# A change to a kernel

A Trainium2 kernel in raw Bass. Each change is traced through the code before it is run; then its result is given, and at the end why.

## The inputs

From the reference program:

~~~python
D_MODEL = 1024
BATCH = 1
SEQ = 256
DEPTH = 1
GRID_W = 64
CTX_LEN = 256
N_MOD = 6
EPS = 1e-6
MLA_HEADS = 4
MLA_Q_RANK = 256
MLA_KV_RANK = 128
MLA_NOPE = 128
MLA_ROPE = 64
MLA_V = 128
MLA_QK = MLA_NOPE + MLA_ROPE
ROPE_AXIS = MLA_ROPE // 2
ROPE_BASE = 10000.0
Q_BLOCK = 128
ML_HEADS = 4
ML_QK = 64
ML_V = 128
ML_CHUNK = 64
CONV_W = 3
FGATE_BIAS_LO = 3.0
FGATE_BIAS_HI = 6.0
MLA_COLS = MLA_Q_RANK + MLA_KV_RANK + MLA_ROPE
ML_COLS = 2 * ML_HEADS * ML_QK + 2 * ML_HEADS * ML_V + 4 * ML_HEADS
IN_COLS = MLA_COLS + ML_COLS
MIX_WIDTH = MLA_HEADS * MLA_V + ML_HEADS * ML_V
PEER_HEADS = 8
N_KEYS = 128
N_EXPERTS = N_KEYS * N_KEYS
PEER_DK = 256
PEER_DKH = PEER_DK // 2
PEER_TOPK = 16
PEER_BLOCK = 128
DEPTH_2 = 2
HEAD_DIM = 64
N_ATTN_HEADS = 8
ATTN_WIDTH = N_ATTN_HEADS * HEAD_DIM
DILATED_PATTERNS = ((128, 1), (512, 4), (2048, 16))
ROPE_THETA = 10000.0
NEG_INF = -1e30
N_DELTA_HEADS = 4
DELTA_DK = 128
DELTA_DV = 128
DELTA_K_WIDTH = N_DELTA_HEADS * DELTA_DK
def setup_inputs(seed=0):
    out = dict(first_inputs(seed))
    for name, value in second_inputs(seed + 1).items():
        if name != "x":
            out[name + "_2"] = value
    return out
def setup_inputs(seed=0):
    import zlib
    import numpy as np
    out = dict(_drawn_inputs(seed))
    spreads = {}
    factors = {'g_norm1': 8.0,
     'g_cq': 8.0,
     'g_ckv': 8.0,
     'g_qn': 8.0,
     'g_kn': 8.0,
     'b_igate': 64.0,
     'g_mlstm': 51.064,
     'g_norm2': 22.992,
     'ffn_conv_b_2': 26.751,
     'dn_norm_w_2': 8.0,
     'norm_pre_mix_2': 4.618,
     'norm_post_mix_2': 7.254,
     'norm_pre_ffn_2': 5.313,
     'norm_post_ffn_2': 7.549}
    for name, (base, spread) in spreads.items():
        noise = np.random.default_rng([zlib.crc32(name.encode()), seed]).standard_normal(out[name].shape)
        drawn = base * np.exp(spread * noise) if base else spread * noise
        out[name] = __import__('jax').numpy.asarray(drawn.astype(out[name].dtype))
    for name, factor in factors.items():
        out[name] = (out[name] * factor).astype(out[name].dtype)
    return out
~~~

## The kernel

This version passes the check below. Parts that the changes do not touch are left out, as marked.

~~~python
from contextlib import ExitStack
import numpy as np
import concourse.bass as bass
from concourse import mybir
F32 = mybir.dt.float32
U32 = mybir.dt.uint32
ALU = mybir.AluOpType
ACT = mybir.ActivationFunctionType
AX = mybir.AxisListType
P = 128
D = 1024
KT = D // P
SEQ, CTX = 256, 256
ALL = SEQ + CTX
# ... lines 15 to 22 left out
DEPTH = 2
# ... lines 24 to 30 left out
WSLOTS = 4
WCOLS = 520
SLOT = KT * WCOLS
IDENT = 0
# ... lines 35 to 42 left out
NCONST = ROPE2 + 4 * AD
BASE = NCONST
def constants():
# ... lines 46 to 62 left out
    count = np.zeros((SEQ, SEQ))
# ... lines 64 to 68 left out
    half = ROPE // 4
# ... lines 70 to 78 left out
    for at, table in ((ROPE1, cos), (ROPE1 + 2 * ROPE, sin), (ROPE2, cos2), (ROPE2 + 2 * AD, sin2)):
# ... lines 80 to 90 left out
def program(nc, a, out):
    with ExitStack() as ctx:
        sems = {}
        def sem(name):
            if name not in sems:
                sems[name] = ctx.enter_context(nc.semaphore(name))
            return sems[name]
        X = ctx.enter_context(nc.sbuf_tensor("residual", [P, 2, D], F32))
        XT = ctx.enter_context(nc.sbuf_tensor("activations_T", [P, KT * ALL], F32))
# ... lines 100 to 103 left out
        AR = ctx.enter_context(nc.sbuf_tensor("arena", [P, AR_N], F32))
        PS = ctx.enter_context(nc.psum_tensor("psum", [P, 8, 512], F32))
        def v(at, *dims, of=AR, parts=P):
            n = int(np.prod(dims))
            assert at + n <= of.shape[-1], (at, dims)
            ap = of[0:parts, at:at + n]
            names = "abcd"[:len(dims)]
            if len(dims) == 1:
                return ap
            return ap.rearrange(f"p ({' '.join(names)}) -> p {' '.join(names)}", **dict(zip(names[1:], dims[1:])))
# ... lines 114 to 119 left out
        ident = v(IDENT, P)
# ... lines 121 to 155 left out
        QROT = v(BASE, 2, 2, 2 * ROPE)
        KROT = v(R4, 4, 2, 2 * ROPE)
# ... lines 158 to 202 left out
        XTP = v(0, KT, SEQ, of=XT)
# ... lines 204 to 210 left out
        CV = v(BASE + 6144, 12, SEQ)
# ... lines 212 to 215 left out
        C0 = BASE + 12288
        QKR = v(C0, 2, 2, 512)
        RTMP = v(C0 + 2048, 2, 512)
        TI = v(C0, 8, P)
        TU = v(C0 + 1024, 8, P)
# ... lines 221 to 232 left out
        MO = v(C0, 2, D)
        YSQ = v(C0 + 3072, D)
        YG = v(C0, 4, 2, SEQ)
        GU = [v(C0 + 3072, 2, SEQ), v(C0 + 3584, 2, SEQ), v(C0 + 7424, 2, SEQ), v(3072, 2, SEQ, of=XT)]
        GU += [v(C0 + 11264 + 512 * n, 2, SEQ) for n in range(3)] + [v(C0 + 4096 + 512 * n, 2, SEQ) for n in range(4)]
        MON = v(C0 + 6144, 2, D)
        BAC = v(C0 + 12800, SEQ)
        TB = [v(at_, 3, 4, 2 * P) for at_ in (BASE + 2048, C0 + 8192)]
# ... lines 241 to 246 stand in the diff
        COUT = v(BASE + 8192, 2, D)
        CQ1, CQ5, OU2 = v(C0 + 2048, 512), v(C0 + 2560, 512), v(2560, 512, of=XT)
        def wo2(L, b):
            n = b % OSLOTS
            if n < 3:
                return v(BASE + 6144 + 2 * D * n, 2, D)
# ... lines 253 to 262 left out
        CW2 = small(DEPTH, 12, 4)
        FW2 = small(DEPTH, 2 * DFF // P, 3)
        FB2 = small(DEPTH, 2 * DFF // P)
        AB2 = small(DEPTH, 8)
# ... lines 267 to 269 left out
        AE, GT, BT, GC, ST1, ST2 = small(4), *(small(2, 4) for _ in range(5))
# ... lines 271 to 292 left out
        def slot8(n, width):
            return RING[:, n % WSLOTS, 0:KT * width].rearrange("p (k n) -> p k n", k=KT)
# ... lines 295 to 317 left out
        for half in range(2):
# ... lines 319 to 323 left out
        PAIRS = AH // 2
        ATT_STEPS = PAIRS + 2
        WIN2 = [(0, 512), (512, 1024), (1024, 1536), (3072, 3592), (1536, 2048), (2048, 2560), (2560, 3072)]
        for L in range(DEPTH):
# ... lines 328 to 338 left out
        SLOTS = [0, 1, 2, 3] + [0, 1, 2, 3, 2, 0, 3, 1, 2, 0, 1, 2, 3, 1, 2, 3, 0] + [1, 2]
        for L in range(DEPTH):
            SLOTS += [(s + L) % WSLOTS for s in [3, 0, 1, 2, 3, 0, 1, 3, 0] + [(1 + b) % WSLOTS for b in range(FBLK)]]
        VECTOR = {4: 6, 5: 7, 6: 8, 7: 11, 8: 12, 11: 14, 10: 15}
        TURN = {b: j + 1 for j, b in enumerate(VECTOR)}
        ON_PE = [n for n in range(len(loads)) if n not in VECTOR.values()]
        previous = {n: max(k for k in range(n) if SLOTS[k] == SLOTS[n]) for n in range(WSLOTS, len(loads))}
        landed, count = [], [0] * WSLOTS
# ... lines 347 to 350 left out
        at = {}
# ... lines 352 to 354 left out
        d_full, d_free, a_full, a_free = sem("d_full"), sem("d_free"), sem("a_full"), sem("a_free")
        block = ctx.enter_context(nc.Block())
        @block.tensor
        def _(pe):
            mm, turn = nc.tensor.matmul, nc.tensor.transpose
            c = {"d": 0, "a": 0, "w": 0}
            def bank_d():
                c["d"] += 1
                if c["d"] > 4:
                    pe.wait_ge(d_free, c["d"] - 4)
                return PS[:, (c["d"] - 1) % 4, :]
# ... lines 366 to 370 left out
            def weights(width=None):
                n = ON_PE[c["w"]]
                c["w"] += 1
                pe.wait_ge(sem(f"w_in{SLOTS[n]}"), landed[n])
                return RING[:, SLOTS[n], :] if width is None else slot8(SLOTS[n], width)
            def was_read(ring, back=0):
                last_read[ON_PE[c["w"] - 1 - back]] = (ring, c[ring])
            LE, NGT, GE, NLT = (tri[:, n, :] for n in range(4))
            ONE, NONE = ones[:, 0, :], ones[:, 1, :]
# ... lines 380 to 559 left out
            sums = [[[(1, NONE), (0, NGT)], [(1, NGT)], [(2, LE)], [(2, ONE), (3, LE)]],
# ... lines 561 to 700 left out
            h2_back(0, bank_d, sem("h2_back"))
# ... lines 702 to 718 left out
            def transposed(m, i, count):
                pe.wait_ge(sem("hn2_ready"), count)
# ... lines 721 to 727 left out
            def first_tile():
# ... lines 729 to 733 left out
                pe.wait_ge(a_free, first["turned"] - 2)
# ... lines 735 to 741 left out
            for i in range(2):
                o0, o1 = bank_d(), bank_d()
                for m in range(PICKS):
# ... lines 745 to 752 left out
                    last = n == max(k for k in summed if k // PICKS == i)
                    pe.wait_ge(sem("diag"), j + 1)
                    pe.wait_ge(sem(f"v_row{n % NV}"), 16 * (n // NV + 1))
# ... lines 756 to 765 stand in the diff
                        if i == 1 and k == 4:
                            pe.wait_ge(a_free, m["qkt"])
                            attend()
                        ins = mm(o, XTP[:, k, i * P:(i + 1) * P], w[:, k, :], start=k == 0, stop=k == KT - 1)
# ... lines 770 to 772 left out
                else:
                    qk = first["qk"] + [slot8(SLOTS[ON_PE[c["w"]]], 512)]
# ... lines 775 to 783 left out
                for i in range(2) if L else (1,):
                    pe.wait_ge(a_free, m["turned"])
                    for b in range(2):
                        o = bank_d()
                        for k in range(KT):
                            if i == 0 and b == 1 and k == 5:
                                pe.wait_ge(sem("out_copied"), 2 * L)
                                pe.wait_ge(sem("out_sums"), 4 * L - 2)
                                transposed(m, 1, 4 * L + 2)
                            ins = mm(o, XTP[:, k, i * P:(i + 1) * P], qk[b][:, k, :], start=k == 0, stop=k == KT - 1)
# ... lines 794 to 799 stand in the diff
                    if h < PAIRS:
                        banks = [bank_d(), bank_d()]
                        for i in range(2):
                            for e in range(2):
                                ins = mm(banks[e][:, i * P:(1 + 2 * i) * P], QKT2[e * AD:(e + 1) * AD, 0, h, i * P:(i + 1) * P],
                                         QKT2[e * AD:(e + 1) * AD, 1, h, 0:(i + 1) * P], start=True, stop=True)
                                if i == 1:
                                    ins.then_inc(d_full, 1)
                    if 1 <= h <= PAIRS:
                        pe.wait_ge(sem("at_p"), PAIRS * L + h)
                        for e in range(2):
                            o = bank_a()
                            for s in range(3):
                                ins = turn(o[:, s * P:(s + 1) * P], ETMP[:, (h - 1) % 2, e, s, :], ident)
                            ins.then_inc(a_full, 1)
                        turned.append(c["a"])
                    if h >= 2:
                        h -= 2
                        pe.wait_ge(a_free, turned[h])
                        o = bank_a()
                        both = o.rearrange("p (e i q) -> p e i q", e=2, i=2)
                        for i in range(2):
                            for s in range(i + 1):
# ... lines 823 to 828 stand in the diff
                    pe.wait_ge(sem("rot2"), 2 * L + wh + 1)
                    for g in range(2):
                        o = bank_a()
                        for q in range(4):
                            f, i = 2 * g + q // 2, q % 2
                            ins = turn(o[:, q * P:(q + 1) * P], QKR[:, wh, i, f * P:(f + 1) * P], ident)
                        ins.then_inc(a_full, 1)
                m["qkt"] = c["a"]
# ... lines 837 to 845 left out
                def rates():
                    pe.wait_ge(sem("four_ready"), 1)
                    pe.wait_ge(a_free, m["ba_groups"])
                    o = bank_a()
                    for i in range(2):
                        ins = mm(o[:, i * 8:i * 8 + 8], BAC[:, i * P:(i + 1) * P], FOUR, start=True, stop=True)
                    ins.then_inc(a_full, 1)
                    m["ba"] = c["a"]
                def decays_summed():
                    pe.wait_ge(sem("g_ready"), L + 1)
                    o = bank_d()
                    mm(o[:, 0:4], tri[:, 1, :], GT[:, 0, :], start=True, stop=True)
                    mm(o[:, 4:8], tri[:, 0, :], GT[:, 1, :], start=True, stop=True).then_inc(d_full, 1)
                    m["gc"] = c["d"]
                def decays_spread():
                    pe.wait_ge(d_free, m["gc"])
                    for g in range(2):
                        o = bank_d()
                        for q in range(4):
                            h, i = 2 * g + q // 2, q % 2
                            ins = turn(o[:, q * P:(q + 1) * P], GC[:, i, h:h + 1].to_broadcast([P, P]), ident)
                        ins.then_inc(d_full, 1)
# ... lines 868 to 888 stand in the diff
                    for i in range(2):
                        o = bank_a()
                        for h in range(DH):
                            ins = turn(o[:, h * P:(h + 1) * P], CV[:, wh * 4 + h, i * P:(i + 1) * P], ident)
                        ins.then_inc(a_full, 1)
                        m["tq"].append(c["a"])
# ... lines 895 to 940 left out
                pe.wait_ge(sem("t_init"), L + 1)
# ... lines 942 to 1051 left out
                            transposed(m, 0, 4 * L + 3)
                        ins = second_tile(b, k)
                    ins.then_inc(d_full, 1)
                was_read("d", 1)
# ... lines 1056 to 1067 stand in the diff
                        o2 = [bank_d(), bank_d()]
                        for i in range(2):
                            if i == 1:
                                transposed(m, 1, 4 * L + 4)
                            pe.wait_ge(a_free, m["turned"])
# ... lines 1073 to 1083 left out
                    if b:
                        made = 4 * fast_block(L, b)
                        t1, t2, t4 = (TB[b % 2][:, n, :, :] for n in range(3))
                        o = bank_d()
                        products(o, 0, 0, 0, w, XTP[:, 0:4, 0:P])
                        products(o, 1, 4, 0, w, XTP[:, 4:8, 0:P]).then_inc(d_full, 1)
                        m["fast"][b] = c["d"]
                        o = bank_d()
                        pe.wait_ge(sem("a_sums"), L + 1)
                        products(o, 0, 4, 256, w, ASUM[3])
                        pe.wait_ge(sem("w_sums"), made + 1)
                        products(o, 1, 0, 0, t1, ASUM[0]).then_inc(d_full, 1)
# ... lines 1096 to 1098 left out
                        products(o, 1, 0, 256, w, ASUM[2]).then_inc(d_full, 1)
                        o = bank_d()
                        pe.wait_ge(sem("w_sums"), made + 4)
                        products(o, 0, 0, 0, t4, XTP[:, 4:8, P:2 * P]).then_inc(d_full, 1)
# ... lines 1103 to 1155 left out
        def _(sp):
            def load(n):
# ... lines 1158 to 1160 left out
                for dst, src in loads[n](SLOTS[n]):
                    sp.dma_start(dst, src).then_inc(sem(f"w_in{SLOTS[n]}"), 16)
# ... lines 1163 to 1169 left out
            ba = a["b_ada"]
            sp.dma_start(BROW[:, :], ba[:, 0:2 * D].to_broadcast([2, 2 * D])).then_inc(sem("brow_in"), 16)
# ... lines 1172 to 1174 left out
            sp.dma_start(ident, a["consts"][:, IDENT:IDENT + P]).then_inc(sem("ident_in"), 16)
            first_load(3)
            sp.dma_start(WIN0[:, :, 448:464], cols(a["w_in"][0], 1984, 2000)).then_inc(sem("win0_in"), 16)
            sp.dma_start(WIN0[:, :, 0:448], cols(a["w_in"][0], 0, 448)).then_inc(sem("win0_in"), 16)
# ... lines 1179 to 1183 left out
            sp.dma_start(CW2[:, :, :, :], a["conv2"].rearrange("p (l f j) -> p l f j", l=DEPTH, j=4)).then_inc(sem("small_in"), 16)
# ... lines 1185 to 1187 left out
            sp.dma_start(AB2[:, :, :], a["decay"].to_broadcast([P, 16]).rearrange("p (l n) -> p l n", l=DEPTH)).then_inc(sem("small_in"), 16)
# ... lines 1189 to 1191 left out
            for dst, piece in ((MODB[:, 0, :], 2), (MODB[:, 1, :], 3), (MODB[:, 2, :], 4), (MODB[:, 3, :], 5)):
                sp.dma_start(dst, ba[:, piece * D:(piece + 1) * D].to_broadcast([P, D])).then_inc(sem("modb_in"), 16)
            for n in range(8, len(loads)):
                if n == at["layers"]:
                    sp.wait_ge(sem("u_used"), AHEAD - 24)
                if n == at["layers"] + 1:
                    sp.wait_ge(sem("u_used"), 2 * PICKS - 3)
                    for h in range(2):
                        sp.dma_start(slot8(SLOTS[n], 512)[:, 4 * h:4 * h + 4, :], cols(a["w_in_2"][0], 512, 1024)[:, 4 * h:4 * h + 4, :]).then_inc(sem(f"keys_half{h}"), 16)
# ... lines 1201 to 1207 left out
        def _(pool):
            nc.gpsimd.memset(HALF[:, :], -0.5).then_inc(sem("half"), 1)
            pool.wait_ge(sem("half"), 1)
            norm = iter(range(1, 100))
            def rsqrt(n, lo=0):
                pool.wait_ge(sem("ms_ready"), next(norm))
# ... lines 1214 to 1306 left out
        def _(act):
            af = nc.scalar.activation
            c = {"a": 0}
            def full():
                c["a"] += 1
                act.wait_ge(a_full, c["a"])
                return PS[:, 4 + (c["a"] - 1) % 4, :]
# ... lines 1314 to 1358 left out
            for f in range(4):
                n = at["ml_qk"][f]
                act.wait_ge(d_full, n)
                act.mul(qkf[f], PS[:, (n - 1) % 4, 0:SEQ if f < 2 else ALL], CONVW[:, f, 1:2]).then_inc(sem("centre_tap"), 1)
# ... lines 1363 to 1472 left out
            for b in range(2):
                n = at["out1"] - 1 + b
                act.wait_ge(d_full, n)
                act.copy(MIX1[:, b, :], PS[:, (n - 1) % 4, :]).then_inc(d_free, 1)
            coming = {2: lambda: queries(0, 1), 7: lambda: scores(0, 1), 24: lambda: queries(0, 2), 31: lambda: scores(0, 2),
                      38: lambda: h2_turned(1), 46: lambda: queries(0, 3), 54: lambda: scores(0, 3), 12: lambda: pick_exp(1), 29: lambda: pick_exp(2)}
            def turned(i):
                for h in range(2):
                    o = full()
                    act.copy(XTP[:, 4 * h:4 * h + 4, i * P:(i + 1) * P], o.rearrange("p (k t) -> p k t", k=4)).then_inc(a_free, 1)
            for n in range(2 * PICKS):
# ... lines 1484 to 1518 left out
                act.mul(DIAG[:, j % ND, :], ident, PICKW[:, i, m:m + 1]).then_inc(sem("diag"), 1)
            for L in range(DEPTH):
                m = at["L"][L]
                def x_squares(i, count):
                    act.wait_ge(sem("x_ready"), count)
# ... lines 1524 to 1536 left out
                def attend():
                    h = next(step)
                    if 1 <= h <= PAIRS:
                        for e in range(2):
                            o = full()
                            act.copy(EPT[:, (h - 1) % 2, e, :, :], o[:, 0:3 * P].rearrange("p (s q) -> p s q", s=3)).then_inc(a_free, 1)
                    if h >= 2:
                        o = full()
                        for e in range(2):
                            ins = act.copy(MIX2[e * AD:(e + 1) * AD, h - 2, :], o[e * AD:(e + 1) * AD, e * SEQ:(e + 1) * SEQ])
                        ins.then_inc(a_free, 1)
                    if h < PAIRS:
                        act.wait_ge(sem("at_max"), PAIRS * L + h + 1)
                        for e in range(2):
                            for i in range(2):
                                n = 4 * h + 2 * e + i
                                t = ETMP[:, h % 2, e, i:1 + 2 * i, :]
                                ins = af(t, t, ACT.Exp, bias=MX[:, n:n + 1], accum_out=SM[:, n:n + 1])
                        ins.then_inc(sem("at_exp"), 1)
                attend()
                values(1)
                o = full()
# ... lines 1559 to 1592 stand in the diff
                        act.copy(TQ[:, wh, i, :], o).then_inc(a_free, 1)
                def z_columns(i):
# ... lines 1595 to 1600 stand in the diff
                squares([(v(C0 + 3072, P), TQ[:, 0, i, h * P:(h + 1) * P], i * 4 + h) for i in range(2) for h in range(DH)])
                z_columns(0)
                columns_turned(2)
# ... lines 1604 to 1614 left out
                def heads_of(T, half, width):
                    o = full()
                    act.copy(T[:, 4 * half:4 * half + 4, :], o[:, 0:4 * width].rearrange("p (h j) -> p h j", h=4)).then_inc(a_free, 1)
# ... lines 1618 to 1661 left out
                for b in range(FBLK):
                    if b:
                        first = m["fast"][b]
                        act.wait_ge(d_full, first)
                        act.copy(CP1, PS[:, (first - 1) % 4, 0:2 * P].rearrange("p (g t) -> p g t", g=2)).then_inc(sem("fast_copy"), 1)
                        act.wait_ge(d_full, first + 1)
                        act.copy(CP5, PS[:, first % 4, 2 * P:4 * P].rearrange("p (g t) -> p g t", g=2)).then_inc(sem("fast_copy"), 1)
# ... lines 1669 to 1690 left out
                act.copy(CQ1, PS[:, 4 + m["acc"] % 4, :]).then_inc(sem("out_copied"), 1)
                out_squares(0, 0, 1)
                act.wait_ge(sem("acc_full"), 4 * L + 4)
                act.copy(CQ5, PS[:, 4 + (m["acc"] + 3) % 4, :]).then_inc(sem("out_copied"), 1)
# ... lines 1695 to 1707 left out
        def _(dve):
            tt, ts, stt, ttr = nc.vector.tensor_tensor, nc.vector.tensor_scalar, nc.vector.scalar_tensor_tensor, nc.vector.tensor_tensor_reduce
            copy = nc.vector.tensor_copy
            c = {"d": 0, "norm": 0}
            def full():
                c["d"] += 1
                dve.wait_ge(d_full, c["d"])
                return PS[:, (c["d"] - 1) % 4, :]
# ... lines 1716 to 1724 left out
            def bcast(ap, at_, shape):
                return ap.unsqueeze(at_).to_broadcast(shape)
# ... lines 1727 to 1731 left out
            def weighted(b):
                n = VECTOR[b]
                dve.wait_ge(sem(f"w_in{SLOTS[n]}"), landed[n])
# ... lines 1735 to 1747 left out
            def all_of(steps):
                for _ in steps:
                    pass
# ... lines 1751 to 1783 left out
            tt(FOUR, FOUR, ident[:, 120:128], ALU.add).then_inc(sem("four_ready"), 1)
# ... lines 1785 to 1833 left out
            for n in range(4):
# ... lines 1835 to 1845 left out
                turned = (QROT if n < 2 else KROT)[:, n, :, :].rearrange("p b (a e) -> p b a e", a=2)
# ... lines 1847 to 1911 left out
            for n, (i, hp) in enumerate(BATCHES):
# ... lines 1913 to 1956 left out
                if n == 2:
# ... lines 1958 to 1972 left out
                    stt(MS[:, 0:1], SS[:, 17:18], 1.0 / D, MS[:, 0:1], ALU.mult, ALU.add).then_inc(sem("ms_ready"), 1)
# ... lines 1974 to 1994 left out
            def search(k):
# ... lines 1996 to 2030 left out
                tt(gw, BEST[:, 0:n, :], BEST[:, 0:n, 0:1].to_broadcast([P, n, TOPK]), ALU.subtract).then_inc(sem("best_ready"), 1)
            def pick_softmax(k):
# ... lines 2033 to 2040 left out
                tt(gw, gw, bcast(SUM2[:, 0:n], 2, [P, n, TOPK]), ALU.mult).then_inc(sem("g_pick"), 1)
# ... lines 2042 to 2047 left out
            def post_norm(i, weighted_by_gain):
# ... lines 2049 to 2052 left out
                stt(MS[:, i:i + 1], SS[:, 17 + 2 * i:18 + 2 * i], 1.0 / D, MS[:, i:i + 1], ALU.mult, ALU.add).then_inc(sem("ms_ready"), 1)
# ... lines 2054 to 2056 left out
                stt(X[:, i, :], MON[:, i, :], RS[:, i:i + 1], X[:, i, :], ALU.mult, ALU.add).then_inc(sem("x_ready"), 1)
# ... lines 2058 to 2068 left out
            def add_row(n):
# ... lines 2070 to 2076 left out
                else:
                    stt(ACC, row, w, ACC, ALU.mult, ALU.add).then_inc(sem("v_added"), 1)
# ... lines 2079 to 2156 left out
            for L in range(DEPTH):
                m = at["L"][L]
                if L == 0:
# ... lines 2160 to 2166 stand in the diff
                        q = QKR[:, wh, i, :]
                        sin = rope2[:, 1, i, :].rearrange("p (f e) -> p f e", f=2)
                        for f in range(2):
                            tt(r[:, :, f, :], o[:, :, 1 - f, :], bcast(sin[:, f, :], 1, [P, AH, AD // 2]), ALU.mult)
                        tt(q.rearrange("p (h e) -> p h e", h=AH), o.rearrange("p h f e -> p h (f e)"), bcast(rope2[:, 0, i, :], 1, [P, AH, AD]), ALU.mult).then_inc(d_free, 1)
# ... lines 2172 to 2176 left out
                def probabilities():
                    h = next(early, None)
                    if h is not None:
                        n = 4 * h
                        dve.wait_ge(sem("at_exp"), PAIRS * L + h + 1)
                        nc.vector.reciprocal(RC[:, n:n + 4], SM[:, n:n + 4])
                        dve.drain()
                        for e in range(2):
                            for i in range(2):
                                t = ETMP[:, h % 2, e, i:1 + 2 * i, :]
                                ins = ts(t, t, RC[:, n + 2 * e + i:n + 2 * e + i + 1], None, ALU.mult)
                        ins.then_inc(sem("at_p"), 1)
                def attend():
                    h = next(step)
                    if h < PAIRS:
                        n = 4 * h
                        for e in range(2):
                            o = full()
                            for i in range(2):
                                seg, m = slice(i * P, (1 + 2 * i) * P), n + 2 * e + i
                                ins = ttr(out=ETMP[:, h % 2, e, i:1 + 2 * i, :].rearrange("p s q -> p (s q)"), in0=o[:, seg], in1=v(DILM + i * P, (i + 1) * P),
                                          scale=float(AD) ** -0.5, scalar=-3e38, op0=ALU.add, op1=ALU.max, accum_out=MN[:, m:m + 1])
                            ins.then_inc(d_free, 1)
                        dve.drain()
# ... lines 2201 to 2241 stand in the diff
                    o = full()
                    copy(MO1[:, i, b * 512:(b + 1) * 512], o).then_inc(d_free, 1)
                for i in range(2):
                    dve.wait_ge(a_free, m["tq"][2 + i])
                    for h in range(DH):
                        e = TQ[:, 1, i, h * P:(h + 1) * P]
                        n = i * 4 + h
                        ttr(out=v(C0 + 4096 + n * P, P), in0=e, in1=e, scale=1.0, scalar=0.0, op0=ALU.mult, op1=ALU.add, accum_out=SS[:, 8 + n:9 + n])
# ... lines 2250 to 2286 left out
                for half in range(2):
                    tt(AM[:, 0, 4 * half:4 * half + 4, :], AT[:, half, :, :], bcast(level[:, 0, :], 1, [P, DH, P]), ALU.mult).then_inc(sem("am_first"), 1)
                for half in range(2):
                    tt(AM[:, 1, 4 * half:4 * half + 4, :], AT[:, half, :, :], bcast(level[:, 1, :], 1, [P, DH, P]), ALU.mult).then_inc(sem("am_second"), 1)
                projected()
                dve.drain()
                for lv in range(7):
# ... lines 2294 to 2298 left out
                    for half in range(2):
                        s = slice(4 * half, 4 * half + 4)
                        if lv == 0:
                            o = full()
                            tt(TU[:, s, :], TU[:, s, :], AM[:, 0, s, :], ALU.subtract)
                            tt(TI[:, s, :], TI[:, s, :], o.rearrange("p (h j) -> p h j", h=4), ALU.subtract).then_inc(d_free, 1)
# ... lines 2305 to 2311 left out
                        else:
                            corner = TU[0:64, s, 64:P]
                            tt(corner, corner, o[0:64, 0:256].rearrange("p (h j) -> p h j", h=4), ALU.subtract).then_inc(d_free, 1)
# ... lines 2315 to 2326 left out
                for e in pairs:
                    o = full()
                    tt(TQ[:, 2, 1, e], TQ[:, 2, 1, e], o[:, 0:2 * P], ALU.subtract).then_inc(d_free, 1)
# ... lines 2330 to 2348 left out
                def mixed_tile1():
                    for b in range(2):
                        e = slice(b * 512, (b + 1) * 512)
                        tt(MON[:, 1, e], full(), NW[:, 1, e], ALU.mult).then_inc(d_free, 1)
                post_norm(0, mixed_tile0)
# ... lines 2354 to 2368 stand in the diff
                    o = full()
                    dve.wait_ge(sem("fast_copy"), copied + 1)
                    dve.drain()
                    tt(CB[:, :, 0, 0:P], o[:, 2 * P:4 * P].rearrange(part, g=2), CP1, ALU.add).then_inc(d_free, 1)
                    o = full()
                    dve.wait_ge(sem("fast_copy"), copied + 2)
                    tt(CP35, o[:, 0:2 * P].rearrange(part, g=2), CP5, ALU.add).then_inc(d_free, 1)
# ... lines 2376 to 2378 left out
                    tt(CU3, o[:, 2 * P:4 * P].rearrange(part, g=2), CU2, ALU.add).then_inc(d_free, 1)
# ... lines 2380 to 2383 left out
                    tt(CB[:, :, 0, P:SEQ], CU3, o[:, 0:2 * P].rearrange(part, g=2), ALU.subtract).then_inc(d_free, 1)
                    dve.drain().then_inc(sem("fast_sums"), 1)
                def weight_sums(b):
                    n = ON_PE[at["ffn_w"][L] + b]
                    w = slot8(SLOTS[n], 512)
                    t1, t2, t4 = (TB[b % 2][:, j, :, :] for j in range(3))
                    b11, b12, b21, b22 = (w[:, k:k + 4, f:f + 256] for k in (0, 4) for f in (0, 256))
                    dve.wait_ge(sem(f"w_in{SLOTS[n]}"), landed[n])
                    if b >= 3:
                        dve.wait_ge(d_full, m["fast"][b - 2] + 3)
                    tt(t1, b12, b11, ALU.subtract).then_inc(sem("w_sums"), 1)
                    dve.drain()
                    tt(b12, b22, b12, ALU.subtract).then_inc(sem("w_sums"), 1)
                    tt(t2, b22, t1, ALU.subtract).then_inc(sem("w_sums"), 1)
                    dve.drain()
                    tt(t4, t2, b21, ALU.subtract).then_inc(sem("w_sums"), 1)
                def out_weight_sums(b):
                    w, (t1, t2), t4 = wo2(L, b), (OT12[b % 2][:, n, :] for n in range(2)), OT4[b % 4]
                    b11, b12, b21, b22 = (w[:, g, h:h + 512] for g in range(2) for h in (0, 512))
# ... lines 2403 to 2410 left out
                    tt(t4, t2, b21, ALU.subtract).then_inc(sem("ow_sums"), 1)
                def out_row_sums(b):
                    s1, s2, s4 = (OS[b % 2][:, n, :] for n in range(3))
                    a11, a21, a12, a22 = (GU[b][:, g, i * P:(i + 1) * P] for g in range(2) for i in range(2))
# ... lines 2415 to 2419 left out
                    tt(s4, a12, s2, ALU.subtract).then_inc(sem("oa_sums"), 1)
# ... lines 2421 to 2465 left out
                u2, u3, c12 = OU2, COUT[:, 1, 0:512], COUT[:, 0, 512:1024]
# ... lines 2467 to 2469 left out
                tt(COUT[:, 0, 0:512], PS[:, 4 + (m["acc"] + 1) % 4, :], CQ1, ALU.add).then_inc(sem("out_sums"), 1)
# ... lines 2471 to 2477 left out
                tt(c12, full(), c12, ALU.add).then_inc(d_free, 1)
# ... lines 2479 to 2485 left out
                tt(u3, u3, full(), ALU.subtract).then_inc(d_free, 1)
# ... lines 2487 to 2524 left out
~~~

## The check

Each version is built for the chip and then run in the instruction-level simulator with its race detector on. The run must end, and the outputs must be finite and agree with the reference within bounds. A version can fail by a data race, a semaphore race, a deadlock, NaN or inf, wrong values, a read of memory that it has not written, or a refusal by the build. The simulator fills memory that was never written with NaN and refuses most reads of bytes that still belong to an earlier tile. The race detector takes semaphore waits and drains, with what follows from them, as order. Queue order serves between TensorE's matmuls and transposes, except in the row-tile case below; on another engine it does not order a compute instruction's write after an earlier compute instruction's read, whatever the distance. It also counts as data races, when nothing orders them, two engines on one PSUM bank and 32-partition quadrant, reads included; two matmuls from different row tiles of one tiling mode into one bank and quadrant; and two Pool instructions in which different Q7 cores both read or both write the same 16 partitions, the cores being counted from each operand's start partition. A wait on an engine's compute instruction covers its earlier compute instructions. Most reads of SBUF or PSUM bytes last written under another tensor's name are refused, padding included.

## Change 1, to the kernel above

~~~diff
--- before.py
+++ after.py
@@ -241,6 +241,10 @@
         ASUM = [v(BASE + 5120, 4, P), v(BASE + 5632, 4, P), v(2048, 4, P, of=XT), v(2560, 4, P, of=XT)]
         CB = v(C0 + 2048, 2, 2, SEQ)
         CP1, CP5, CP35, CU2, CU3 = (v(C0 + 6144 + 256 * n, 2, P) for n in range(5))
+        ASUM2 = [v(BASE + 3072, 4, P), v(BASE + 3584, 4, P), v(2048, 4, P, of=XT), v(2560, 4, P, of=XT)]
+        CVT = [v(at_, 3, 4, 2 * P) for at_ in (BASE + 9216, C0, BASE + 9216)]
+        CVB = [v(at_, 2, 2, SEQ) for at_ in (C0 + 6656, C0 + 5120, C0 + 6656)]
+        VP1, VP5, VP35, VU2, VU3 = (v(C0 + 11264 + 256 * n, 2, P) for n in range(5))
         OT12 = [v(C0 + 8192 + 1024 * n, 2, 512) for n in range(2)]
         OT4 = [v(at_, 512) for at_ in (C0 + 10240, BASE + 2048, BASE + 2560, BASE + 3072)]
         OS = [v(BASE + 3584 + 512 * n, 3, P) for n in range(2)]
@@ -756,10 +760,16 @@
                     mm(o0, DIAG[:, j % ND, :], VROWS[n % NV][:, 0:512], start=m == 0, stop=last)
                     mm(o1, DIAG[:, j % ND, :], VROWS[n % NV][:, 512:1024], start=m == 0, stop=last).then_inc(sem("v_used"), 1)
                 pe.drain().then_inc(d_full, 3 if i else 2)
-            at["L"], at["ffn_w"] = [], []
+            at["L"], at["ffn_w"], at["mix_w"] = [], [], []
             for L in range(DEPTH):
                 m = following if L else first
                 at["L"].append(m)
+                def products(bank, half, k0, f0, tiles, moving):
+                    for g in range(2):
+                        e = slice((2 * half + g) * P, (2 * half + g + 1) * P)
+                        for k in range(4):
+                            ins = mm(bank[:, e], tiles[:, k0 + k, f0 + g * P:f0 + (g + 1) * P], moving[:, k, :], start=k == 0, stop=k == 3)
+                    return ins
                 def values(i, w):
                     o = bank_a()
                     for k in range(KT):
@@ -794,6 +804,7 @@
                         ins.then_inc(d_full, 1)
                 was_read("d", 1)
                 was_read("d")
+                m["mixer_turned"] = m["turned"]
                 step, turned = iter(range(ATT_STEPS)), []
                 def attend():
                     h = next(step)
@@ -823,6 +834,7 @@
                                 ins = mm(both[:, :, i, :], V2[:, s, h * P:(h + 1) * P], EPT[:, h % 2, :, i + s, :], start=s == 0, stop=s == i)
                         ins.then_inc(a_full, 1)
                         m["attended"] = c["a"]
+                at["mix_w"].append(c["w"])
                 w = weights(512)
                 values(0, w)
                 for wh in range(2):
@@ -868,21 +880,34 @@
                 m["conv"] = []
                 for b in range(3):
                     w = weights(512)
-                    for g in range(2):
-                        o = bank_d()
-                        for f in (2 * g, 2 * g + 1):
-                            for k in range(KT):
-                                ins = mm(o[:, (f % 2) * SEQ:(f % 2 + 1) * SEQ], w[:, k, f * P:(f + 1) * P], XTP[:, k, :], start=k == 0, stop=k == KT - 1)
-                        ins.then_inc(d_full, 1)
-                        m["conv"].append(c["d"])
-                        if g == 1:
-                            was_read("d")
-                        if b == 0 and g == 0:
-                            rates()
-                        if 2 * b + g < ATT_STEPS - 1:
-                            attend()
-                        if b == 2:
-                            (decays_spread if g else decays_summed)()
+                    t1, t2, t4 = (CVT[b][:, n, :, :] for n in range(3))
+                    o = bank_d()
+                    products(o, 0, 0, 0, w, XTP[:, 0:4, 0:P])
+                    products(o, 1, 4, 0, w, XTP[:, 4:8, 0:P]).then_inc(d_full, 1)
+                    m["conv"].append(c["d"])
+                    o = bank_d()
+                    pe.wait_ge(sem("x_sums"), L + 1)
+                    products(o, 0, 4, 256, w, ASUM2[3])
+                    pe.wait_ge(sem("cv_sums"), 4 * (3 * L + b) + 1)
+                    products(o, 1, 0, 0, t1, ASUM2[0]).then_inc(d_full, 1)
+                    if b == 0:
+                        rates()
+                    attend()
+                    if b == 2:
+                        decays_summed()
+                    o = bank_d()
+                    pe.wait_ge(sem("cv_sums"), 4 * (3 * L + b) + 3)
+                    products(o, 0, 0, 0, t2, ASUM2[1])
+                    products(o, 1, 0, 256, w, ASUM2[2]).then_inc(d_full, 1)
+                    m["conv"].append(c["d"])
+                    o = bank_d()
+                    pe.wait_ge(sem("cv_sums"), 4 * (3 * L + b) + 4)
+                    products(o, 0, 0, 0, t4, XTP[:, 4:8, P:2 * P]).then_inc(d_full, 1)
+                    was_read("d")
+                    if b < 2:
+                        attend()
+                    else:
+                        decays_spread()
                 m["tq"] = []
                 def columns_turned(wh):
                     pe.wait_ge(sem("cv_silu"), 6 * L + 2 * wh + 2)
@@ -1056,12 +1081,6 @@
                 was_read("d")
                 m["ffn"], m["fast"] = [], {}
                 at["ffn_w"].append(c["w"])
-                def products(bank, half, k0, f0, tiles, moving):
-                    for g in range(2):
-                        e = slice((2 * half + g) * P, (2 * half + g + 1) * P)
-                        for k in range(4):
-                            ins = mm(bank[:, e], tiles[:, k0 + k, f0 + g * P:f0 + (g + 1) * P], moving[:, k, :], start=k == 0, stop=k == 3)
-                    return ins
                 for b in range(FBLK):
                     w = weights(512)
                     if b == 0:
@@ -1559,34 +1578,46 @@
                 act.copy(BAC, o[:, 0:SEQ]).then_inc(a_free, 1)
                 def silus(lo, hi):
                     for g in range(lo, hi):
-                        act.wait_ge(d_free, m["conv"][g])
+                        act.wait_ge(sem("cv_done"), 6 * L + g + 1)
                         af(CV[:, 2 * g:2 * g + 2, :], CV[:, 2 * g:2 * g + 2, :], ACT.Silu).then_inc(sem("cv_silu"), 1)
-                for g in range(6):
-                    n = m["conv"][g]
+                def taps(b):
+                    act.wait_ge(sem("cv_added"), 3 * L + b + 1)
+                    for g in range(2):
+                        for f in range(2):
+                            n = 4 * b + 2 * g + f
+                            ins = act.mul(CV[:, n, :], CVB[b][:, f, g, :], CW2[:, L, n, 3:4])
+                        ins.then_inc(sem("cv_tap"), 1)
+                for b in range(3):
+                    n = m["conv"][2 * b]
+                    part = "p (g t) -> p g t"
                     act.wait_ge(d_full, n)
-                    for f in range(2):
-                        ins = act.mul(CV[:, 2 * g + f, :], PS[:, (n - 1) % 4, f * SEQ:(f + 1) * SEQ], CW2[:, L, 2 * g + f, 3:4])
-                    ins.then_inc(sem("cv_tap"), 1)
-                    if g == 0:
+                    if b:
+                        act.wait_ge(sem("cv_added"), 3 * L + b)
+                    act.copy(VP1, PS[:, (n - 1) % 4, 0:2 * P].rearrange(part, g=2)).then_inc(sem("cv_copy"), 1)
+                    act.wait_ge(d_full, n + 1)
+                    act.copy(VP5, PS[:, n % 4, 2 * P:4 * P].rearrange(part, g=2)).then_inc(sem("cv_copy"), 1)
+                    if b == 0:
                         o = full()
                         ob = o[:, 0:16].rearrange("p (i n) -> p i n", i=2)
                         act.copy(BT[:, :, :], ob[:, :, 0:4])
                         act.copy(ST1[:, :, :], ob[:, :, 4:8]).then_inc(a_free, 1)
-                    if g < ATT_STEPS - 1:
+                    else:
+                        taps(b - 1)
+                    attend()
+                    if b == 0:
                         attend()
-                    if g == 2:
+                    if b == 1:
                         act.wait_ge(sem("sp_in"), L + 1)
                         af(ST2[:, :, :], ST1[:, :, :], ACT.Abs)
                         af(AE[:, :], AB2[:, L, 0:4], ACT.Exp)
                         af(BT[:, :, :], BT[:, :, :], ACT.Exp, scale=-1.0)
                         act.drain()
                         af(ST2[:, :, :], ST2[:, :, :], ACT.Exp, scale=-1.0).then_inc(sem("sp_exp"), 1)
-                    if g == 3:
+                        attend()
                         act.wait_ge(sem("sp_plus1"), L + 1)
                         af(ST2[:, :, :], ST2[:, :, :], ACT.Ln).then_inc(sem("sp_ln"), 1)
-                        silus(0, 3)
-                    if g == 4:
-                        silus(3, 4)
+                        silus(0, 2)
+                silus(2, 4)
                 def columns_turned(wh):
                     for i in range(2):
                         o = full()
@@ -1595,6 +1626,7 @@
                     o = full()
                     act.copy(Z2[:, i, :], o).then_inc(a_free, 1)
                 columns_turned(0)
+                taps(2)
                 columns_turned(1)
                 silus(4, 6)
                 act.drain()
@@ -2160,7 +2192,56 @@
                     dve.drain()
                     pre_norm(1, 1)
                     dve.wait_ge(sem("rope2_in"), 16)
+                def quarter_sums(w, t1, t2, t4, done):
+                    b11, b12, b21, b22 = (w[:, k:k + 4, f:f + 256] for k in (0, 4) for f in (0, 256))
+                    tt(t1, b12, b11, ALU.subtract).then_inc(done, 1)
+                    dve.drain()
+                    yield
+                    tt(b12, b22, b12, ALU.subtract).then_inc(done, 1)
+                    tt(t2, b22, t1, ALU.subtract).then_inc(done, 1)
+                    dve.drain()
+                    yield
+                    tt(t4, t2, b21, ALU.subtract).then_inc(done, 1)
+                def token_sums(sums, turned, done):
+                    dve.wait_ge(a_free, turned)
+                    s1, s2, s3, s4 = sums
+                    a11, a12, a21, a22 = (XTP[:, k:k + 4, t:t + P] for t in (0, P) for k in (0, 4))
+                    tt(s1, a21, a22, ALU.add)
+                    tt(s3, a11, a21, ALU.subtract)
+                    dve.drain()
+                    tt(s2, s1, a11, ALU.subtract)
+                    dve.drain()
+                    tt(s4, a12, s2, ALU.subtract).then_inc(done, 1)
+                def block_of(n, width=512):
+                    n = ON_PE[at["mix_w"][L] + n]
+                    dve.wait_ge(sem(f"w_in{SLOTS[n]}"), landed[n])
+                    return slot8(SLOTS[n], width)
+                def conv_weight_sums(b):
+                    w = block_of(2 + b)
+                    yield from quarter_sums(w, *(CVT[b][:, n, :, :] for n in range(3)), sem("cv_sums"))
+                part = "p (g t) -> p g t"
+                def first_sums(c11, copied, count):
+                    o = full()
+                    dve.wait_ge(copied, count + 1)
+                    dve.drain()
+                    tt(c11, o[:, 2 * P:4 * P].rearrange(part, g=2), VP1, ALU.add).then_inc(d_free, 1)
+                    o = full()
+                    dve.wait_ge(copied, count + 2)
+                    tt(VP35, o[:, 0:2 * P].rearrange(part, g=2), VP5, ALU.add).then_inc(d_free, 1)
+                def last_sums(c12, c21, c22, done):
+                    o = full()
+                    tt(VU2, o[:, 0:2 * P].rearrange(part, g=2), VP1, ALU.add)
+                    dve.drain()
+                    tt(VU3, o[:, 2 * P:4 * P].rearrange(part, g=2), VU2, ALU.add).then_inc(d_free, 1)
+                    tt(c12, VU2, VP35, ALU.add)
+                    dve.drain()
+                    tt(c22, VU3, VP5, ALU.add)
+                    o = full()
+                    tt(c21, VU3, o[:, 0:2 * P].rearrange(part, g=2), ALU.subtract).then_inc(d_free, 1)
+                    dve.drain().then_inc(done, 1)
                 for i in range(2):
+                    if i == 1:
+                        token_sums(ASUM2, m["mixer_turned"], sem("x_sums"))
                     for wh in range(2):
                         o = full().rearrange("p (h f e) -> p h f e", h=AH, f=2)
                         r = RTMP[:, wh, :].rearrange("p (h f e) -> p h f e", h=AH, f=2)
@@ -2201,41 +2282,61 @@
                         ts(MX[:, n:n + 4], MN[:, n:n + 4], -1.0, None, ALU.mult).then_inc(sem("at_max"), 1)
                 if L == 0:
                     dve.wait_ge(sem("consts_late"), 16)
+                all_of(conv_weight_sums(0))
                 attend()
-                for g in range(6):
-                    probabilities()
-                    o = full()
+                def convolved_group(g):
                     dve.wait_ge(sem("cv_tap"), 6 * L + g + 1)
                     for s in range(1, 4):
                         for f in range(2):
                             y = CV[:, 2 * g + f, s:SEQ]
-                            ins = stt(y, o[:, f * SEQ:(f + 1) * SEQ - s], CW2[:, L, 2 * g + f, 3 - s:4 - s], y, ALU.mult, ALU.add)
+                            ins = stt(y, CVB[g // 2][:, f, g % 2, 0:SEQ - s], CW2[:, L, 2 * g + f, 3 - s:4 - s], y, ALU.mult, ALU.add)
                         if s < 3:
                             dve.drain()
-                    ins.then_inc(d_free, 1)
-                    if g < ATT_STEPS - 1:
+                    ins.then_inc(sem("cv_done"), 1)
+                dve.wait_ge(a_free, m["qkt"])
+                weight_sums = conv_weight_sums(1)
+                for b in range(3):
+                    cb = CVB[b]
+                    probabilities()
+                    first_sums(cb[:, :, 0, 0:P], sem("cv_copy"), 2 * (3 * L + b))
+                    if b < 2:
                         attend()
-                    if g == 1:
-                        dve.wait_ge(a_free, m["ba"])
-                        tt(ST1[:, :, :], ST1[:, :, :], bcast(AB2[:, L, 4:8], 1, [P, 2, 4]), ALU.add).then_inc(sem("sp_in"), 1)
-                    if g == 2:
+                    if b == 0:
+                        next(weight_sums)
+                        next(weight_sums)
+                    else:
+                        convolved_group(2 * b - 2)
+                    if b == 1:
                         dve.wait_ge(sem("sp_exp"), L + 1)
                         ts(ST2[:, :, :], ST2[:, :, :], 1.0, None, ALU.add).then_inc(sem("sp_plus1"), 1)
                         ts(ST1[:, :, :], ST1[:, :, :], 0.0, None, ALU.max)
                         ts(BT[:, :, :], BT[:, :, :], 1.0, None, ALU.add)
                         dve.drain()
                         nc.vector.reciprocal(BT[:, :, :], BT[:, :, :]).then_inc(sem("bt_ready"), 1)
-                    if g == 3:
+                    probabilities()
+                    if b:
+                        convolved_group(2 * b - 1)
+                    if b == 2:
+                        o = full()
+                        copy(GC[:, :, :], o[:, 0:8].rearrange("p (i h) -> p i h", i=2)).then_inc(d_free, 1)
+                    last_sums(cb[:, :, 1, 0:P], cb[:, :, 0, P:SEQ], cb[:, :, 1, P:SEQ], sem("cv_added"))
+                    if b == 0:
+                        attend()
+                        all_of(weight_sums)
+                        dve.wait_ge(a_free, m["ba"])
+                        tt(ST1[:, :, :], ST1[:, :, :], bcast(AB2[:, L, 4:8], 1, [P, 2, 4]), ALU.add).then_inc(sem("sp_in"), 1)
+                    if b == 1:
+                        attend()
+                        all_of(conv_weight_sums(2))
                         dve.wait_ge(sem("sp_ln"), L + 1)
                         tt(ST1[:, :, :], ST1[:, :, :], ST2[:, :, :], ALU.add)
                         dve.drain()
                         stt(GT[:, :, :], ST1[:, :, :], -1.0, bcast(AE[:, :], 1, [P, 2, 4]), ALU.mult, ALU.mult).then_inc(sem("g_ready"), 1)
-                    if g == 4:
-                        o = full()
-                        copy(GC[:, :, :], o[:, 0:8].rearrange("p (i h) -> p i h", i=2)).then_inc(d_free, 1)
-                        for T in (TI, TU):
-                            ins = copy(T[:, :, :], bcast(ident, 1, [P, 8, P]))
-                        ins.then_inc(sem("t_init"), 1)
+                for T in (TI, TU):
+                    ins = copy(T[:, :, :], bcast(ident, 1, [P, 8, P]))
+                ins.then_inc(sem("t_init"), 1)
+                for g in (4, 5):
+                    convolved_group(g)
                 share = iter([(b, 0) for b in range(2)])
                 def projected():
                     b, i = next(share)
@@ -2354,15 +2455,7 @@
                 pre_norm(0, 2 * L + 2)
                 post_norm(1, mixed_tile1)
                 pre_norm(1, 2 * L + 2)
-                dve.wait_ge(a_free, m["turned"])
-                s1, s2, s3, s4 = ASUM
-                a11, a12, a21, a22 = (XTP[:, k:k + 4, t:t + P] for t in (0, P) for k in (0, 4))
-                tt(s1, a21, a22, ALU.add)
-                tt(s3, a11, a21, ALU.subtract)
-                dve.drain()
-                tt(s2, s1, a11, ALU.subtract)
-                dve.drain()
-                tt(s4, a12, s2, ALU.subtract).then_inc(sem("a_sums"), 1)
+                token_sums(ASUM, m["turned"], sem("a_sums"))
                 def column_sums(b):
                     copied = 2 * fast_block(L, b)
                     part = "p (g t) -> p g t"
~~~

### Trace

1. The hunks in order.
- Views: `ASUM2` (BASE+3072..4096, XT 2048..3072), `CVT` (BASE+9216..12288, C0..C0+3072, then the first again), `CVB` (C0+6656..7680, C0+5120..6144, the first again), `VP1..VU3` (C0+11264..12544).
- PE: `products` moves up; `mixer_turned` and `mix_w` are recorded; each conv block becomes four d banks gated by `x_sums` and `cv_sums`.
- ACT: `cv_copy` copies, `taps(b)` from `CVB`, silus on `cv_done`.
- DVE: generators for weight sums, `token_sums`, `first_sums`, `last_sums`, `convolved_group`; `t_init` moves after the blocks. The FFN token sums now use the shared helper.

2. Is the algebra right? s1=a21+a22, s2=s1-a11, s3=a11-a21, s4=a12-s2; t1=b12-b11, t2=b22-t1, t3=b22-b12 in place, t4=t2-b21. Bank one holds a11·b11 and a12·b21, and their sum is c11. Bank two holds s4·b22 and s1·t1; bank three s2·t2 and s3·t3; bank four a22·t4. `VU2` = P1+P6, `VU3` = +P7, c12 = VU2+P3+P5, c22 = VU3+P5, c21 = VU3-P4. This is the Winograd form. The call passes c12 as `cb[:, :, 1, 0:P]` (feature half 1, tokens 0..127), c21 as half 0 with late tokens, c22 as the rest. Correct.

3. Feature index: `CVB` dims are (tile within half, half, token). Taps read `CVB[b][:, f, g, :]` into tile 4b+2g+f, and half g, tile f is feature tile 2g+f. DVE reads `[:, f, g % 2, ...]` for tile 2g+f of all groups. For g=5, f=1, both name tile 11. They match.

4. Bank order on d, numbered from attention step 0. PE: A0 = 1,2; block 0 = 3,4; A1 = 5,6; 7,8; A2 = 9,10; block 1 = 11,12; A3 = 13,14; 15,16; block 2 = 17,18; decays_summed = 19; 20,21; spread = 22,23. DVE takes `attend` 1,2; `first_sums` 3,4; 5,6; `last_sums` 7,8; 9,10; 11,12; 13,14; 15,16; 17,18; GC 19; 20,21. Identical. ACT's `n` is 3, 11, 17, and it reads banks `(n-1)%4` and `n%4`, the first two of each block.

5. Does ACT collide with DVE in one PSUM bank? DVE waits `copied, count + 1` before reading the first bank and `count + 2` before the second. Only DVE then raises `d_free`, so PE reuse also follows ACT's read. `count` = 2(3L+b), two copies per block. Closed.

6. Number of attention steps: with `ATT_STEPS = PAIRS + 2` and 8 heads of 64 in pairs, there are 6. PE: one in values, then 2+2+1 = 6. ACT: one, then 2 (b=0), 2 (b=1), 1 (b=2) = 6. DVE: one plus 2+2 = 5, where only steps 0..3 do anything (`if h < PAIRS`). `probabilities` is still called six times.

7. Deadlock trace.
- Block 0: PE's second bank waits `x_sums` 1 and `cv_sums` 1. DVE issued `token_sums` in the rotation loop and `all_of(conv_weight_sums(0))` before `attend()`. ACT copies twice, takes the rates bank, then attends 1, which needs `at_p` 1 (DVE's first `probabilities`) and `at_max` 2 (DVE's attend after `first_sums`). DVE's second `probabilities` needs `at_exp` 2, now available. ACT's step 2 needs `at_max` 3, raised after `last_sums(0)`, which waits for no later ACT work.
- Block 1: ACT copies after `cv_added` 1, taps(0), attends 3 (`at_p` 3, `at_max` 4, both issued by then). DVE's group 0 needs `cv_tap` 1; `sp_exp` follows ACT step 3 and `sp_in`, raised at the end of DVE block 0. ACT step 4 needs PE's fourth bank and `at_p` 4, from DVE's second call in block 1. `sp_ln` follows, before DVE's block 2.
- Block 2: decays_summed needs `g_ready`, raised before. Groups 2 and 3 need taps(1), which needs `cv_added` 2. Groups 4 and 5 need taps(2), behind ACT's columns_turned(0); that waits on silus(0,2), already done, and on PE's definition-order turn after spread. Spread banks 22,23 need `d_free` 18 and 19, and GC waits for 19. No cycle in the printed part.

8. Can token_sums wait on the wrong count? `m["mixer_turned"]` is captured after the qk loop, where in layer 1 `transposed(m, 1, 4 * L + 2)` has already run, so it covers both tiles. PE itself waits `a_free, m["turned"]` before i=1, independently of DVE's i=1 work. `m["turned"]` is overwritten later for the FFN, but the capture avoids that.

9. Weight slots: `WIN2` orders q, k, v, the 520-wide block, three conv blocks, so `2 + b` from `mix_w` is right. Layer 0 slots are 3,0,1 for conv. The in-place write to b12 follows t1's read by a drain. PE touches f 256.. of rows k 0..3 only in `products(o, 1, 0, 256, w, ASUM2[2])`, after `cv_sums` 3. The slot's next load rests on `was_read("d")` after bank four, which waited on `cv_sums` 4, so DVE's reads are covered.

10. Overlap `CVT[1]` (C0..C0+3072) with `QKR` and `RTMP`: `dve.wait_ge(a_free, m["qkt"])` stands before its first write, and ACT's copies follow PE's reads. RTMP is DVE's own; `attend` drains after it. TI/TU then overwrite C0..C0+2048 after `full()` on block 1's fourth bank, past PE's reads. Ordered.

11. `CVT[2]` reuses `CVT[0]`: its first write comes after `last_sums` of block 1, long after block 0's fourth bank was full. `CVB[2]` reuses `CVB[0]`: ACT's taps(0) are covered by `cv_tap` 2 in `convolved_group(1)`, and DVE's own reads by `dve.drain()` in `first_sums`. VP buffers: ACT waits `cv_added` b, incremented on a drain.

12. Same-engine dependences on DVE: VU2 → drain → VU3 and c12; VU3 → drain → c22, c21. VP35 is separated from c12 by that first drain. The Trainium skill says a same-engine read after write is unsafe without order, and each has one. In the stt chain, drains stand between shifts. BT and ST1 on ACT: copies in block 0, Exp/Abs after `sp_in`, itself behind `a_free, m["ba"]`.

13. Legality: each sum takes at most one PSUM tensor input, as the Trainium skill's PSUM page asks of VectorE; each bank holds 512 fp32; outputs are fp32. The name `weight_sums` is first a generator and later a function, but each use follows its own binding. Semaphores grow by five.

14. The definitions at C0+3072..12288, BASE..6144 and the output-weight load waits are left out, so who lived under `ASUM2`, `CVB` and `VP` cannot be checked. If TQ lies on `CVT[2]`, ACT's TQ writes wait on `a_full` of turns issued after PE's last read. The printed scratch at C0+4096..5120 and `BAC` at C0+12800 miss the new views.

15. Weighing: no fault follows from printed lines. The riskiest access is `CVT[1]` over `QKR`, closed by `dve.wait_ge(a_free, m["qkt"])`. What remains is hidden overlap, chiefly `ASUM2` and `CVB`. The forecast is a pass.

Verdict before the run: it passes the check (chance of passing: 79 in 100).

### Result

The version passed the check. It also gave the right result on a Trainium2 chip.

## Why change 1 passed

A near version failed with a data race:

~~~text
RaceCondition: Single-core race (core 0)
WRITE(arena) without proper synchronization with prior op READ(arena) which is DVE instruction #1456, but this WRITE is only synchronized with DVE instructions through #1455.
Prior Instruction I-13171 : DVE TensorTensor wait:S[d_full]>=93 out=[dt.float32@arena_set+27152:[[28248, 128], [1, 256]]] in=[dt.float32@psum_set:[[4096, 128], [1, 256]], dt.float32@arena_set+26384:[[28248, 128], [1, 256]]] op=AluOpType.add 
Current Instruction I-9969 : ACT TensorCopy wait:S[d_full]>=95 out=[dt.float32@arena_set+26384:[[28248, 128], [1, 256]]] in=[dt.float32@psum_set+1024:[[4096, 128], [1, 256]]]  update:S[cv_copy]++1
~~~

From that version to this one:

~~~diff
--- before.py
+++ after.py
@@ -1592,4 +1592,6 @@
                     part = "p (g t) -> p g t"
                     act.wait_ge(d_full, n)
+                    if b:
+                        act.wait_ge(sem("cv_added"), 3 * L + b)
                     act.copy(VP1, PS[:, (n - 1) % 4, 0:2 * P].rearrange(part, g=2)).then_inc(sem("cv_copy"), 1)
                     act.wait_ge(d_full, n + 1)
~~~

The tightest place is `VP1`, one buffer for all three blocks. `last_sums` on DVE still reads it for `VU2` while ACT may already be at the next block's copy. The line that keeps it right is `act.wait_ge(sem("cv_added"), 3 * L + b)`. That semaphore rises on `dve.drain().then_inc(done, 1)` at the end of `last_sums`.

The near version lacked only that guarded wait. Its message pairs DVE's read at 26384 (output 27152, 768 further on, hence `VU2`) with ACT's copy into 26384. The waits are `d_full` 93 and 95, two banks apart: block 1's third bank and block 2's first. PE's fill of 95 does not need the `VU2` sum.

ACT's latest DVE order there fits `silus(0, 2)`, which waits for `convolved_group(1)`, directly before `last_sums`. That matches "only synchronized with DVE instructions through #1455", the read being #1456.

From block 0 to 1, ACT's attention step 2 already waits for `at_max`, raised after `last_sums`. The same wait covers `VP5` there. From block 1 to 2, `VP5` is safe too: bank `n + 1` needs a `cv_sums` count that DVE raises after block 1's `last_sums`. Block 1's own first count would not serve, since `next(weight_sums)` raises it before block 0's `last_sums`.

The deciding rule comes from the message and the check: a write needs a semaphore order after another engine's read. The skill pages agree that engines synchronize only through semaphores.

The trace in hindsight. Step 11 decided it: "ACT waits cv_added b, incremented on a drain" is the line whose absence made the near version race. Recounted: banks 15 and 17 in step 4 differ by two, as 93 and 95 do; the attention steps are 6, 6 and 5; the new semaphores are five. Step 15 names `CVT[1]` over `QKR` as the riskiest access, while the near version broke at `VP1`; that `CVT[1]` wait was not removed in any run shown. Step 14's doubt about owners under `ASUM2`, `CVB` and `VP` rested on left-out lines; the pass settles it for the simulator, and the chip run gave the right result. Step 9's slots and step 7's `columns_turned` order also lean on left-out lines.

To carry over. When one scratch buffer is filled by ScalarE and read by VectorE over successive blocks, check each block boundary separately for a wait from the last read to the next fill, since unrelated waits may cover one boundary and not the next.
